# A change to a kernel

A Trainium2 kernel in Tile. Each change is traced through the code before it is run; then its result is given, and at the end why.

## The inputs

From the reference program:

~~~python
D_MODEL = 1024
BATCH = 1
SEQ = 1024
DEPTH = 1
GRID_W = 64
CTX_LEN = 256
D_BRANCH = D_MODEL // 2
NA_HEAD_DIM = 64
NA_HEADS = D_BRANCH // NA_HEAD_DIM
WIN_ROWS = 8
WIN_COLS = 16
Q_COLS = 16
BAND_COLS = min(Q_COLS + WIN_COLS, GRID_W)
SHORT_CONV_W = 3
CONF_CONV_W = 31
N_BRANCH = 3
EPS = 1e-6
NEG_INF = -1e30
A_Q = 0 * D_BRANCH
A_K = 1 * D_BRANCH
A_V = 2 * D_BRANCH
A_Z = 3 * D_BRANCH
B_B = 4 * D_BRANCH
B_C = 5 * D_BRANCH
B_V = 6 * D_BRANCH
B_Z = 7 * D_BRANCH
C_GLU = 8 * D_BRANCH
C_Z = 10 * D_BRANCH
GATES = 11 * D_BRANCH
D_IN = GATES + N_BRANCH * D_MODEL
kernel_name = 'hybrid_na_shortconv_conformer_dit'
_drawn_inputs = setup_inputs
def setup_inputs(seed: int = 0) -> dict:
    key = jax.random.key(seed)
    ks = jax.random.split(key, 20)
    def nrm(k, shape, scale):
        return jax.random.normal(k, shape, jnp.float32) * scale
    return {
        'x': nrm(ks[0], (BATCH, SEQ, D_MODEL), 1.0),
        'c': nrm(ks[1], (BATCH, D_MODEL), 1.0),
        'ctx': nrm(ks[2], (BATCH, CTX_LEN, D_MODEL), 1.0),
        'c_ctx': nrm(ks[3], (D_MODEL,), 1.0),
        'norm_g': 1.0 + nrm(ks[4], (DEPTH, D_MODEL), 0.05),
        'w_ada': nrm(ks[5], (DEPTH, D_MODEL, 3 * D_MODEL), D_MODEL ** -0.5),
        'b_ada': nrm(ks[6], (DEPTH, 3 * D_MODEL), 0.02),
        'w_in': nrm(ks[7], (DEPTH, D_MODEL, D_IN), D_MODEL ** -0.5),
        'q_norm_g': 1.0 + nrm(ks[8], (DEPTH, NA_HEAD_DIM), 0.05),
        'k_norm_g': 1.0 + nrm(ks[9], (DEPTH, NA_HEAD_DIM), 0.05),
        'rpb': nrm(ks[10], (DEPTH, NA_HEADS, 2 * WIN_ROWS - 1, 2 * WIN_COLS - 1), 0.1),
        'conv_short_w': nrm(ks[11], (DEPTH, SHORT_CONV_W, D_BRANCH), SHORT_CONV_W ** -0.5),
        'conv_conf_w': nrm(ks[12], (DEPTH, CONF_CONV_W, D_BRANCH), CONF_CONV_W ** -0.5),
        'conv_conf_b': nrm(ks[13], (DEPTH, D_BRANCH), 0.02),
        'ln_conf_g': 1.0 + nrm(ks[14], (DEPTH, D_BRANCH), 0.05),
        'ln_conf_b': nrm(ks[15], (DEPTH, D_BRANCH), 0.02),
        'w_out_a': nrm(ks[16], (DEPTH, D_BRANCH, D_MODEL), D_BRANCH ** -0.5),
        'w_out_b': nrm(ks[17], (DEPTH, D_BRANCH, D_MODEL), D_BRANCH ** -0.5),
        'w_out_c': nrm(ks[18], (DEPTH, D_BRANCH, D_MODEL), D_BRANCH ** -0.5),
        'w_o': nrm(ks[19], (DEPTH, D_MODEL, D_MODEL), D_MODEL ** -0.5),
    }
def setup_inputs(seed=0):
    import zlib
    import numpy as np
    out = dict(_drawn_inputs(seed))
    spreads = {}
    factors = {'ctx': 3.369,
     'q_norm_g': 8.0,
     'k_norm_g': 8.0,
     'rpb': 49.503,
     'conv_conf_b': 8.0,
     'ln_conf_g': 7.172,
     'ln_conf_b': 27.228}
    for name, (base, spread) in spreads.items():
        noise = np.random.default_rng([zlib.crc32(name.encode()), seed]).standard_normal(out[name].shape)
        drawn = base * np.exp(spread * noise) if base else spread * noise
        out[name] = __import__('jax').numpy.asarray(drawn.astype(out[name].dtype))
    for name, factor in factors.items():
        out[name] = (out[name] * factor).astype(out[name].dtype)
    return out
~~~

## The kernel

This version passes the check below.

~~~python
from contextlib import ExitStack
import concourse.bass as bass
import concourse.tile as tile
from concourse import mybir
from concourse._compat import with_exitstack
from concourse.masks import make_identity
F32 = mybir.dt.float32
F32R = mybir.dt.float32r
BF16 = mybir.dt.bfloat16
AF = mybir.ActivationFunctionType
ALU = mybir.AluOpType
AX = mybir.AxisListType
PSUM = bass.MemoryType.PSUM
DRAM = bass.MemoryType.DRAM
P = 128
D = 1024
KT = 8
S = 1024
L = 256
EPS = 1e-6
HD = 64
IMG_W = 48
TYPE_OFF = (0, 288, 672)
MASK_N = 960
MASK_PAD = 1024
WARM = 10
NT = 2
ROWS = 14
LAG = 3
EARLY = 6
RAW1 = 6
CTX_AT = (8, 3, 3, 3)
ZB_AHEAD = 3
LO_POOL, LO_POOL2, W_POOL = (7,), (4, 5, 6, 7), (0, 1, 2, 4, 5, 6)
CTX_ROWS = {0: 1, 1: 2, 2: 3, 3: 4, 4: 5, 5: 6, 6: 7, 7: 7}
@with_exitstack
def tile_hybrid(ctx: ExitStack, tc, x, xT, cx, cond, crow, ng, w_ada, b_ada, wqkv, wz,
                wout, wo, qg, kg, rpbs, mask, cs, cf, cfb, lng, lnb, out):
    nc = tc.nc
    pe, act, dve, pool = nc.tensor, nc.scalar, nc.vector, nc.gpsimd
    cst = ctx.enter_context(tc.tile_pool(name="cst", bufs=1))
    hp_pool = ctx.enter_context(tc.tile_pool(name="hT", bufs=1))
    wp = ctx.enter_context(tc.tile_pool(name="w", bufs=9))
    dram = ctx.enter_context(tc.tile_pool(name="dram", bufs=1, space=DRAM))
    mctx = ExitStack()
    ps_m = mctx.enter_context(tc.tile_pool(name="ps_m", bufs=2, space=PSUM))
    ps_q = mctx.enter_context(tc.tile_pool(name="ps_q", bufs=1, space=PSUM))
    cst.tile([P, 56], F32, name="pad0")
    ident = cst.tile([P, P], F32, name="ident")
    make_identity(nc, ident)
    ones = cst.tile([P, P], F32, name="ones")
    pool.memset(ones, 1.0)
    half_neg = cst.tile([P, 8], F32, name="half_neg")
    pool.memset(half_neg, -0.5)
    def const(src, shape, name):
        t = cst.tile(shape, F32, name=name)
        nc.sync.dma_start(t, src)
        return t
    def rsqrt_mean(dst, ss, n, k):
        pool.tensor_scalar(out=dst, in0=ss, scalar1=1.0 / n, scalar2=EPS, op0=ALU.mult, op1=ALU.add)
        pool.tensor_tensor(out=dst, in0=dst, in1=half_neg[:, :k], op=ALU.pow)
    def split_chunk(src, n, lo_eng, raw=None):
        if raw is None:
            raw = wp.tile([P, 384], F32, tag="wr", name="wr", bufs=3)
            nc.sync.dma_start(raw[:, :n], src)
        hi = wp.tile([P, 384], F32R, tag="wh", name="wh")
        act.copy(hi[:, :n], raw[:, :n])
        lo = wp.tile([P, 384], F32R, tag="wl", name="wl")
        state["lo"] = lo_eng.tensor_tensor(out=lo[:, :n], in0=raw[:, :n], in1=hi[:, :n].bitcast(F32), op=ALU.subtract)
        return hi, lo
    def load_w(src, kts, lo_eng):
        parts = []
        for k0 in range(0, kts, 3):
            n = min(3, kts - k0)
            hi, lo = split_chunk(src[:, k0 * P : (k0 + n) * P], n * P, lo_eng)
            for i in range(n):
                parts.append((hi[:, i * P : (i + 1) * P], lo[:, i * P : (i + 1) * P]))
        return parts
    def mm3(ps, terms):
        n = len(terms)
        for i, (ah, al, bh, bl) in enumerate(terms):
            pe.matmul(ps, ah, bh, start=i == 0, stop=False)
            pe.matmul(ps, ah, bl, start=False, stop=False)
            pe.matmul(ps, al, bh, start=False, stop=i == n - 1)
    def qkv_weights(hp):
        return [split_chunk(wqkv[hp, :, k * 384 : (k + 1) * 384], 384, (dve, pool)[k % 2]) for k in range(KT)]
    vd = [dram.tile([S, P], F32, name=f"vd{i}") for i in range(4)]
    yad = [dram.tile([P, S], F32, name=f"yad{i}") for i in range(4)]
    ud = [dram.tile([P, S], F32, name=f"ud{i}") for i in range(4)]
    zad = [dram.tile([P, S], F32, name=f"zad{i}") for i in range(4)]
    zbd = [dram.tile([P, S], F32, name=f"zbd{i}") for i in range(ZB_AHEAD)]
    ZA, BG, CG, BV, BZ, CA, CGL, CZ, GT = 0, 4, 8, 12, 16, 20, 24, 28, 32
    B512 = [slice(0, 512), slice(512, 1024)]
    state = {}
    qg8 = cst.tile([P, 1], F32, name="qg8")
    kgn = cst.tile([P, 1], F32, name="kgn")
    def qkv(hp, w=None, cts=None, first=(), psc=None, mid=None):
        w = w or qkv_weights(hp)
        qT = a1.tile([P, S], F32, tag="qT", name="qT")
        kT = a1.tile([P, 8, P], F32, tag="kT", name="kT")
        kcT = a1.tile([P, L], F32, tag="kcT", name="kcT")
        tms = []
        def image(ts):
            for t in ts:
                sl = slice(t * P, (t + 1) * P)
                if t < len(first):
                    ps = first[t]
                else:
                    ps = ps_m.tile([P, 512], F32, tag="m", name="ps")
                    mm3(ps[:, :384], [(hcols(0, k, sl), hcols(1, k, sl), w[k][0], w[k][1]) for k in range(KT)])
                tm = a1.tile([P, 256], F32, tag="tm", name="tm", bufs=5)
                raw = a1.tile([P, 384], F32, tag="raw", name="raw", bufs=3)
                act.copy(raw, ps[:, :384])
                norm(raw[:, :256], tm, 4)
                nc.scalar.dma_start(vd[hp][sl, :], raw[:, 256:])
                tms.append(tm)
                if t % 4 == 3:
                    hf = t // 4
                    ps = ps_q.tile([P, 512], F32, tag="q", name="psq")
                    v = ps.rearrange("p (b r c) -> p r b c", b=4, r=8, c=16)
                    for i in range(4):
                        pe.transpose(out=v[:, 2 * i : 2 * i + 2], in_=tms[i][:, :P], identity=ident)
                    act.activation(qT[:, hf * 512 : hf * 512 + 512], ps, AF.Identity, scale=qg8)
                    ps = ps_q.tile([P, 512], F32, tag="q", name="psk")
                    v = ps.rearrange("p (j r c) -> p r j c", j=8, r=8, c=8)
                    for i in range(4):
                        pe.transpose(out=v[:, 2 * i : 2 * i + 2], in_=tms[i][:, P:], identity=ident)
                    act.activation(kT[:, :, hf * HD : hf * HD + HD], ps.rearrange("p (j n) -> p j n", j=8), AF.Identity, scale=kgn)
                    tms.clear()
        def values():
            vb = a1.tile([P, 8, P], F32, tag="vb", name="vb")
            vsrc = vd[hp].rearrange("(r j c) d -> j r c d", r=16, j=8, c=8)
            for j in range(8):
                nc.sync.dma_start(vb[:, j, :], vsrc[j])
            return vb
        def context():
            vc = [a1.tile([P, 2, P], F32R, tag=f"vc{h}", name="vc") for h in range(2)]
            pc = psc or [ps_m.tile([P, 512], F32, tag="m", name="psc"), ps_q.tile([P, 512], F32, tag="q", name="psc")]
            for k in range(KT):
                if cts:
                    cht = cts[k // 2][:, k % 2]
                else:
                    cht = a1.tile([P, 2 * L], F32R, tag="cht", name="cht", bufs=4)
                    nc.sync.dma_start(cht.bitcast(F32), chd[k])
                wh, wl = w[k][0][:, 128:384], w[k][1][:, 128:384]
                for t in range(2):
                    o = pc[t][:, :256]
                    a, b = cht[:, t * P : t * P + P], cht[:, L + t * P : L + t * P + P]
                    pe.matmul(o, a, wh, start=k == 0, stop=False)
                    pe.matmul(o, a, wl, start=False, stop=False)
                    pe.matmul(o, b, wh, start=False, stop=k == KT - 1)
            pst_ = ps_q.tile([P, 512], F32, tag="q", name="pskc")
            for t in range(2):
                tm = a1.tile([P, 256], F32, tag="tm", name="tmc", bufs=5)
                raw = a1.tile([P, 384], F32, tag="raw", name="rawc", bufs=3)
                act.copy(raw[:, :256], pc[t][:, :256])
                norm(raw[:, :P], tm[:, :P], 2)
                pe.transpose(out=pst_[:, t * P : (t + 1) * P], in_=tm[:, :P], identity=ident)
                for h in range(2):
                    hs = slice(h * HD, h * HD + HD)
                    hi, lo = vc[h][:, t, hs], vc[h][:, t, HD - h * HD : P - h * HD]
                    src = raw[:, P + h * HD : P + h * HD + HD]
                    act.copy(hi, src)
                    pool.tensor_tensor(out=lo, in0=src, in1=hi.bitcast(F32), op=ALU.subtract)
            act.activation(kcT, pst_[:, :L], AF.Identity, scale=kgn)
            return vc
        if mid:
            image(range(8))
            mid()
            vc = context()
        else:
            image(range(CTX_AT[hp]))
            vc = context()
            image(range(CTX_AT[hp], 8))
        vb = values()
        state[hp] = (qT, kT, kcT, vb, vc)
    def norm(ps, dst, n):
        sq = a1.tile([P, 256], F32, tag="sqh", name="sqh", bufs=1)
        act.activation(sq[:, : n * HD], ps, AF.Square)
        ss = cst.tile([P, 4], F32, tag="ssh", name="ssh", bufs=3)
        dve.tensor_reduce(out=ss[:, :n], in_=sq[:, : n * HD].rearrange("p (h d) -> p h d", d=HD), axis=AX.X, op=ALU.add)
        rsqrt_mean(ss[:, :n], ss[:, :n], HD, n)
        dve.tensor_tensor(out=dst.rearrange("p (h d) -> p h d", d=HD), in0=ps.rearrange("p (h d) -> p h d", d=HD),
                          in1=ss[:, :n].rearrange("p (h o) -> p h o", o=1).broadcast_to([P, n, HD]), op=ALU.mult)
    hlf = [[hp_pool.tile([P, 2, 512], F32R, name=f"ha{k}") for k in range(KT)]]
    def hcols(part, k, sl):
        o = sl.start // 512
        return hlf[o][k][:, part, sl.start - o * 512 : sl.stop - o * 512]
    rp = ctx.enter_context(tc.tile_pool(name="rp", bufs=6, side="right"))
    chd = dram.tile([KT, P, 2 * L], F32, name="chd")
    def tmp(name="tmp"):
        return rp.tile([P, 512], F32, tag="tmp", name=name)
    a1ctx = ExitStack()
    a1 = a1ctx.enter_context(tc.tile_pool(name="a1", bufs=1))
    A_t = cst.tile([P, KT, 2], F32, name="A_t")
    B_t = cst.tile([P, KT, 2], F32, name="B_t")
    def glu(i, load=None):
        for _ in glu_steps(i, load):
            pass
    def glu_steps(i, load=None):
        sg = []
        load = load or (lambda src: load_w(src, KT, pool))
        w = load(wz[CGL + i])
        for b in range(2):
            ps = ps_m.tile([P, 512], F32, tag="m", name="gps")
            mm3(ps, [(w[k][0], w[k][1], hcols(0, k, B512[b]), hcols(1, k, B512[b])) for k in range(KT)])
            t = tmp("flt")
            act.activation(t, ps, AF.Sigmoid)
            sg.append(t)
        yield
        w = load(wz[CA + i])
        for b in range(2):
            ps = ps_m.tile([P, 512], F32, tag="m", name="aps")
            mm3(ps, [(w[k][0], w[k][1], hcols(0, k, B512[b]), hcols(1, k, B512[b])) for k in range(KT)])
            dve.tensor_tensor(out=sg[b], in0=ps, in1=sg[b], op=ALU.mult)
            nc.sync.dma_start(ud[i][:, B512[b]], sg[b])
    with tc.tile_pool(name="st", bufs=1) as st, tc.tile_pool(name="ps_t", bufs=1, space=PSUM) as pst:
        zr = rp.tile([P, 512], F32R, tag="tmp", name="zr")
        dve.tensor_copy(zr, half_neg[:, 0:1].broadcast_to([P, 512]))
        warm = pst.tile([P, 512], F32, tag="t", name="warm", bufs=NT)
        for i in range(WARM):
            pe.matmul(warm, zr[:, :P], zr, start=True, stop=True)
        def row4k(name, dt=F32):
            return st.tile([P, D], dt, tag="row", name=name, bufs=ROWS)
        def four(t):
            return t.rearrange("p (a b n) -> p a b n", a=2, b=2)
        def two(t):
            return t.rearrange("p (a n) -> p a n", a=2)
        cond_t = const(cond, [P, KT, 2], "cond_t")
        sig = cst.tile([P, KT, 2], F32, name="sig")
        act.activation(sig, cond_t, AF.Sigmoid)
        dve.tensor_tensor(out=cond_t, in0=cond_t, in1=sig, op=ALU.mult)
        def silu_rows(i):
            r = row4k("sc1") if i else st.tile([P, D], F32, name="sc")
            for h in range(2):
                ps = pst.tile([P, 512], F32, tag="t", name="c_ps", bufs=NT)
                for k in range(4):
                    pe.transpose(out=ps[:, k * P : k * P + P], in_=cond_t[:, 4 * h + k, i : i + 1].broadcast_to([P, P]), identity=ident)
                if i:
                    act.copy(r[:, B512[h]], ps)
                else:
                    dve.tensor_copy(r[:, B512[h]], ps)
            return four(r)
        def load_w_ada(k):
            ws = []
            for j in (1, 0):
                w = four(hp_pool.tile([P, D], F32, tag=f"hb{7 - 2 * k - j}", name="wada") if 2 * k + j < EARLY else row4k("wada"))
                nc.sync.dma_start(w, four(w_ada[j, k]))
                ws.append(w)
            return ws
        def load_x(src, t, x_):
            nc.sync.dma_start(x_, four(src[t * P : (t + 1) * P, :]))
            return x_
        def normed(xt, eng=dve):
            sq = st.tile([P, 2, 2, 256], BF16, tag="sq", name="sq")
            ss = st.tile([P, 1], F32, tag="ss", name="ss", bufs=2)
            act.activation(sq, xt, AF.Square, accum_out=ss)
            rs = st.tile([P, 1], F32, tag="rs", name="rs", bufs=2)
            rsqrt_mean(rs, ss, D, 1)
            eng.tensor_scalar(out=xt, in0=xt, scalar1=rs, scalar2=None, op0=ALU.mult)
            return xt
        def modulated(k, tiles, i, hi, lo, on=act, sub=dve):
            n = len(tiles) * P
            pt = pst.tile([P, 512], F32, tag="t", name="xT_ps", bufs=NT)
            for j, xt in enumerate(tiles):
                pe.transpose(out=pt[:, j * P : (j + 1) * P], in_=xt[:, k // 4, k % 4 // 2, k % 2 * P : k % 2 * P + P], identity=ident)
            a, b = A_t[:, k, i : i + 1], B_t[:, k, i : i + 1]
            act.activation(hi, pt[:, :n], AF.Identity, bias=b, scale=a)
            xh = st.tile([P, 512], F32, tag="xh", name="xh", bufs=3)
            if on is act:
                act.activation(xh[:, :n], pt[:, :n], AF.Identity, bias=b, scale=a)
            else:
                dve.tensor_scalar(out=xh[:, :n], in0=pt[:, :n], scalar1=a, scalar2=b, op0=ALU.mult, op1=ALU.add)
            sub.tensor_tensor(out=lo, in0=xh[:, :n], in1=hi.bitcast(F32), op=ALU.subtract)
        sc = silu_rows(0)
        ng_t = const(ng, [P, KT], "ng_t")
        b_t = const(b_ada, [P, 24], "b_t")
        b1 = cst.tile([P, KT], F32, name="b1")
        pool.tensor_scalar(out=b1, in0=b_t[:, 8:16], scalar1=1.0, scalar2=None, op0=ALU.add)
        x0 = [load_x(x, t, four(a1.tile([P, D], F32, tag=("qT", "kT", "vb")[t], name="xt")) if t < 3 else four(row4k("xt"))) for t in range(4)]
        wa = [load_w_ada(0)]
        scx = silu_rows(1)
        first = [ps_m.tile([P, 512], F32, tag="m", name="ps") for t in range(2)]
        first += [pst.tile([P, 512], F32, tag="k", name="ps", bufs=3) for t in range(3)]
        first.append(ps_q.tile([P, 512], F32, tag="q", name="ps"))
        dx = st.tile([P, KT, 2], F32, name="dx")
        w0 = []
        def image_ada(k):
            junk = st.tile([P, 2, 2, 256], BF16, tag="junk", name="junk", bufs=1)
            da = st.tile([P, 2], F32, tag="da", name="da", bufs=2)
            for j in range(2):
                dve.scalar_tensor_tensor(out=junk, in0=wa[k][j], scalar=1.0, in1=sc, op0=ALU.mult, op1=ALU.mult,
                                         accum_out=da[:, j : j + 1])
            dve.tensor_scalar(out=A_t[:, k, 0:1], in0=da[:, 0:1], scalar1=b1[:, k : k + 1], scalar2=ng_t[:, k : k + 1], op0=ALU.add, op1=ALU.mult)
            state["ada"] = dve.tensor_scalar(out=B_t[:, k, 0:1], in0=da[:, 1:2], scalar1=b_t[:, k : k + 1], scalar2=None, op0=ALU.add)
        def ctx_ada(i):
            k, j = i // 2, i % 2
            w, d = wa[k][j], dx[:, k, j : j + 1]
            if i not in CTX_ROWS:
                junk = st.tile([P, 2, 2, 256], BF16, tag="junk", name="junk", bufs=1)
                dve.scalar_tensor_tensor(out=junk, in0=w, scalar=1.0, in1=scx, op0=ALU.mult, op1=ALU.mult, accum_out=d)
            else:
                pool.tensor_tensor(out=w, in0=w, in1=scx, op=ALU.mult)
                sq = st.tile([P, 2, 2, 256], BF16, tag="sq", name="sq")
                act.activation(sq, w, AF.Identity, accum_out=d)
        image_ada(0)
        for xt in x0:
            normed(xt)
        x1, lo_ins = [], []
        def outer(k, ts):
            for t in ts:
                o, sl = first[t][:, :384], slice(t * P, t * P + P)
                pe.matmul(o, hcols(0, k, sl), w0[k][0], start=k == 0, stop=False)
                pe.matmul(o, hcols(0, k, sl), w0[k][1], start=False, stop=False)
                pe.matmul(o, hcols(1, k, sl), w0[k][0], start=False, stop=k == KT - 1)
        hlf.append([])
        def second(k):
            hlf[1].append(hp_pool.tile([P, 2, 512], F32R, tag=f"hb{k}", name=f"hb{k}"))
            modulated(k, x1, 0, hcols(0, k, slice(512, 768)), hcols(1, k, slice(512, 768)), act, (dve, pool)[k in LO_POOL2])
            outer(k, (4, 5))
        for k in range(KT):
            raw = tmp("wraw")[:, :384]
            nc.sync.dma_start(raw, wqkv[0, :, k * 384 : k * 384 + 384])
            w0.append(split_chunk(None, 384, (dve, pool)[k in W_POOL], raw))
            if k:
                wa.append(load_w_ada(k))
                image_ada(k)
            modulated(k, x0, 0, hcols(0, k, B512[0]), hcols(1, k, B512[0]), act, (dve, pool)[k in LO_POOL])
            outer(k, range(4))
            lo_ins.append(state["lo"].ins)
            with tc.issue_after(lo_ins[-1]):
                for i in range(2 * KT):
                    if CTX_ROWS.get(i) == k:
                        ctx_ada(i)
            if k == 1:
                x1 += [normed(load_x(x, t, four(row4k("xt")))) for t in (4, 5)]
            if k >= LAG:
                second(k - LAG)
        for k in range(KT - LAG, KT):
            second(k)
        with tc.issue_after(state["ada"].ins):
            for i in range(2 * KT):
                if i not in CTX_ROWS:
                    ctx_ada(i)
        qg_t = const(qg, [P, 1], "qg_t")
        kg_t = const(kg, [P, 1], "kg_t")
        dve.tensor_scalar(out=qg8, in0=qg_t, scalar1=HD ** -0.5, scalar2=None, op0=ALU.mult)
        dve.tensor_scalar(out=kgn, in0=kg_t, scalar1=-1.0, scalar2=None, op0=ALU.mult)
        def rest_image():
            x1 = [normed(load_x(x, t, four(row4k("xt")))) for t in (6, 7)]
            for k in range(KT):
                modulated(k, x1, 0, hcols(0, k, slice(768, S)), hcols(1, k, slice(768, S)), (act, dve)[k % 4 > 0])
        rest_image()
        xc = [normed(load_x(cx, t, four(row4k("xt"))), (dve, pool)[t]) for t in range(2)]
        pool.tensor_tensor(out=A_t[:, :, 1], in0=dx[:, :, 0], in1=b1, op=ALU.add)
        pool.tensor_tensor(out=A_t[:, :, 1], in0=A_t[:, :, 1], in1=ng_t, op=ALU.mult)
        pool.tensor_tensor(out=B_t[:, :, 1], in0=dx[:, :, 1], in1=b_t[:, :8], op=ALU.add)
        ch0 = []
        def load_rows(src):
            hi, lo = row4k("ghi", F32R), row4k("glo", F32R)
            for o in range(0, D, 384):
                sl = slice(o, min(o + 384, D))
                raw = wp.tile([P, 384], F32, tag="wr", name="wr", bufs=3)
                n = sl.stop - o
                nc.sync.dma_start(raw[:, :n], src[:, sl])
                act.copy(hi[:, sl], raw[:, :n])
                dve.tensor_tensor(out=lo[:, sl], in0=raw[:, :n], in1=hi[:, sl].bitcast(F32), op=ALU.subtract)
            return [(hi[:, k * P : k * P + P], lo[:, k * P : k * P + P]) for k in range(KT)]
        def context_h():
            for k in range(0, KT, 2):
                c = two(row4k("ch0", F32R))
                for i in range(2):
                    modulated(k + i, xc, 1, c[:, i, :L], c[:, i, L:], dve, pool)
                nc.sync.dma_start(chd[k : k + 2].rearrange("k p n -> p k n"), c.bitcast(F32))
                ch0.append(c)
        def middle():
            g = glu_steps(0, load_rows)
            for c in (0, 1, 0):
                context_h() if c else next(g, None)
        w1raw = []
        for k in range(0, RAW1, 2):
            r = row4k("w1raw")
            nc.sync.dma_start(r[:, :768], wqkv[1, :, k * 384 : k * 384 + 768])
            w1raw += [r[:, :384], r[:, 384:768]]
        qkv(0, w0, ch0, first, [pst.tile([P, 512], F32, tag="k", name="psc", bufs=3) for _ in range(2)], middle)
        w1 = [split_chunk(wqkv[1, :, k * 384 : k * 384 + 384], 384, (dve, pool)[k % 2], w1raw[k] if k < RAW1 else None)
              for k in range(KT)]
    with tc.tile_pool(name="at", bufs=1, reuse_waits="tile") as at, \
            tc.tile_pool(name="ps_s", bufs=1, space=PSUM) as ps_s, \
            tc.tile_pool(name="ps_p", bufs=2, space=PSUM) as ps_p:
        mk = []
        mka = at.tile([P, 2, MASK_PAD], BF16, name="mka")
        for hf in range(2):
            m = mka[:, hf]
            for i in range(3):
                o, n = TYPE_OFF[i], (288, 384, 288)[i]
                mt_ = tmp("mt_")
                nc.sync.dma_start(mt_[:, :n], mask[hf, :, o : o + n])
                act.copy(m[:, o : o + n], mt_[:, :n])
            mk.append(m)
        qlz = []
        for h in range(2):
            t = at.tile([P, S], F32R, name=f"qlz{h}")
            pool.memset(t[HD - h * HD : P - h * HD].bitcast(F32), 0.0)
            qlz.append(t)
        pbuf = []
        for i in range(4):
            t = at.tile([P, 768], F32, name=f"pbuf{i}")
            pad = t[:, :512].rearrange("p (j m) -> p j m", j=4)
            pool.memset(pad[:, :, 96:] if i % 2 == 0 else pad[:, :, :32], 0.0)
            pbuf.append(t)
        def stacks(hp, h):
            qT, kT, kcT, vb, vc = state[hp]
            hs = slice(h * HD, h * HD + HD)
            os = slice(HD - h * HD, P - h * HD)
            qd = at.tile([P, S], F32R, tag=f"qd{h}", name="qd")
            ql = qlz[h]
            ks = at.tile([P, 8, P], F32R, tag=f"ks{h}", name="ks")
            kc = at.tile([P, L], F32R, tag=f"kc{h}", name="kc")
            vs = at.tile([P, 8, P], F32R, tag=f"vs{h}", name="vs")
            dve.tensor_copy(qd[hs], qT[hs])
            dve.tensor_copy(qd[os], qT[hs])
            dve.tensor_tensor(out=ql[hs], in0=qT[hs], in1=qd[hs].bitcast(F32), op=ALU.subtract)
            act.copy(kc[hs], kcT[hs])
            dve.tensor_tensor(out=kc[os], in0=kcT[hs], in1=kc[hs].bitcast(F32), op=ALU.subtract)
            act.copy(ks[hs], kT[hs])
            dve.tensor_tensor(out=ks[os], in0=kT[hs], in1=ks[hs].bitcast(F32), op=ALU.subtract)
            act.copy(vs[:, :, hs], vb[:, :, hs])
            pool.tensor_tensor(out=vs[:, :, os], in0=vb[:, :, hs], in1=vs[:, :, hs].bitcast(F32), op=ALU.subtract)
            return qd, ql, ks, kc, vs, vc[h]
        def attend(hp):
            ya = at.tile([P, 16, 64], F32, tag="ya", name="ya", bufs=1)
            for h in range(2):
                head = 2 * hp + h
                qd, ql, ks, kc, vs, vc = stacks(hp, h)
                hs = slice(h * HD, h * HD + HD)
                os = slice(HD - h * HD, P - h * HD)
                vt = []
                for hf in range(2):
                    v = at.tile([P, 12, IMG_W], F32, tag="vimg", name="vimg", bufs=2)
                    nc.sync.dma_start(v, rpbs[head, :, 4 - 4 * hf : 16 - 4 * hf])
                    vt.append(v)
                for cb in range(4):
                    j0, j1 = max(0, 2 * cb - 1), min(8, 2 * cb + 3)
                    n = j1 - j0
                    ty = (0, 1, 1, 2)[cb]
                    jj = j0 - (2 * cb - 1)
                    pts = []
                    for hf in range(2):
                        bias = at.tile([P, 384], F32, tag="bias", name="bias", bufs=3)
                        bv = bias[:, : n * 96].rearrange("p (j r c) -> p j r c", j=n, r=12)
                        iv = vt[hf][:, :, jj * 8 : (jj + n) * 8].rearrange("p r (j c) -> p j r c", j=n)
                        mv = mk[hf][:, TYPE_OFF[ty] : TYPE_OFF[ty] + n * 96].rearrange("p (j r c) -> p j r c", j=n, r=12)
                        pool.tensor_tensor(out=bv, in0=mv, in1=iv, op=ALU.subtract)
                        sl = ps_s.tile([P, 512], F32, tag="sl", name="sl")
                        sc = ps_s.tile([P, 512], F32, tag="sc", name="sc")
                        qs = slice(hf * 512 + cb * P, hf * 512 + cb * P + P)
                        rs = slice(hf * 32, hf * 32 + 96)
                        slv = sl[:, : n * 96].rearrange("p (j m) -> p j m", j=n)
                        pe.matmul(sc[:, :L], qd[:, qs], kc, start=True, stop=False)
                        pe.matmul(sc[:, :L], ql[:, qs], kc, start=False, stop=True)
                        pe.matmul(slv, qd[:, qs], ks[:, j0:j1, rs], start=True, stop=False)
                        pe.matmul(slv, ql[:, qs], ks[:, j0:j1, rs], start=False, stop=True)
                        mn = cst.tile([P, 4], F32, tag="mn", name="mn", bufs=4)
                        dve.tensor_reduce(out=mn[:, 0:1], in_=sc[:, :L], axis=AX.X, op=ALU.min)
                        pt = pbuf[(cb % 2) * 2 + hf]
                        pl = pt[:, :512].rearrange("p (j m) -> p j m", j=4)[:, :n, rs]
                        dve.tensor_tensor_reduce(pl, slv, bias[:, : n * 96].rearrange("p (j m) -> p j m", j=n),
                                                 1.0, mn[:, 0:1], ALU.add, ALU.min, mn[:, 1:2])
                        act.activation(pt[:, 512:768], sc[:, :L], AF.Exp, bias=mn[:, 1:2], scale=-1.0, accum_out=mn[:, 2:3])
                        act.activation(pl, pl, AF.Exp, bias=mn[:, 1:2], scale=-1.0, accum_out=mn[:, 3:4])
                        dve.tensor_tensor(out=mn[:, 0:1], in0=mn[:, 2:3], in1=mn[:, 3:4], op=ALU.add)
                        dve.reciprocal(out=mn[:, 0:1], in_=mn[:, 0:1])
                        dve.tensor_scalar(out=pl, in0=pl, scalar1=mn[:, 0:1], scalar2=None, op0=ALU.mult)
                        dve.tensor_scalar(out=pt[:, 512:768], in0=pt[:, 512:768], scalar1=mn[:, 0:1], scalar2=None, op0=ALU.mult)
                        pts.append(pt)
                    chunks = [(c * P, vs[:, j0 + c, :]) for c in range(n)] + [(512 + t * P, vc[:, t, :]) for t in range(2)]
                    py = ps_s.tile([P, 512], F32, tag="py", name="py")
                    for g in range(0, n + 2, 2):
                        m = min(2, n + 2 - g)
                        pp = ps_p.tile([P, 512], F32, tag="pp", name="pp")
                        for c in range(m):
                            o = chunks[g + c][0]
                            for hf in range(2):
                                pe.transpose(out=pp[:, c * 256 + hf * P : c * 256 + hf * P + P],
                                             in_=pts[hf][:, o : o + P], identity=ident)
                        ph = at.tile([P, 512], F32R, tag="ph", name="ph", bufs=3)
                        act.copy(ph[:, : m * 256], pp[:, : m * 256])
                        plo = at.tile([P, 512], F32R, tag="plo", name="plo", bufs=3)
                        dve.tensor_tensor(out=plo[:, : m * 256], in0=pp[:, : m * 256], in1=ph[:, : m * 256].bitcast(F32), op=ALU.subtract)
                        for c in range(m):
                            a = chunks[g + c][1]
                            cs_ = slice(c * 256, c * 256 + 256)
                            pe.matmul(py[:, :256], a, ph[:, cs_], start=g + c == 0, stop=False)
                            pe.matmul(py[:, :256], a, plo[:, cs_], start=False, stop=g + c == n + 1)
                    yl = at.tile([P, 256], F32, tag="yl", name="yl", bufs=2)
                    act.copy(yl[hs], py[os, :256])
                    dve.tensor_tensor(out=ya[hs, :, cb * 16 : cb * 16 + 16],
                                      in0=py[hs, :256].rearrange("p (r c) -> p r c", c=16),
                                      in1=yl[hs].rearrange("p (r c) -> p r c", c=16), op=ALU.add)
            nc.sync.dma_start(yad[hp], ya.rearrange("p r c -> p (r c)"))
        def silu_out(ct, dst):
            w = load_w(wz[ct], KT, pool)
            for b in range(2):
                ps = ps_m.tile([P, 512], F32, tag="m", name="zaps")
                mm3(ps, [(w[k][0], w[k][1], hcols(0, k, B512[b]), hcols(1, k, B512[b])) for k in range(KT)])
                t = tmp("flt")
                act.activation(t, ps, AF.Sigmoid)
                dve.tensor_tensor(out=t, in0=ps, in1=t, op=ALU.mult)
                nc.sync.dma_start(dst[:, B512[b]], t)
        for hp in range(4):
            attend(hp)
            if hp < 3:
                qkv(hp + 1, w1 if hp == 0 else None)
            if hp < 3:
                glu(hp + 1)
        for i in range(4):
            silu_out(ZA + i, zad[i])
        for i in range(ZB_AHEAD):
            silu_out(BZ + i, zbd[i])
        ahead = {}
        for dm in range(2):
            w = load_w(wz[GT + KT + dm], KT, pool)
            ahead[1, dm] = []
            for b in range(2):
                ps = ps_m.tile([P, 512], F32, tag="m", name="gps")
                mm3(ps, [(w[k][0], w[k][1], hcols(0, k, B512[b]), hcols(1, k, B512[b])) for k in range(KT)])
                t = tmp("gsig")
                act.activation(t, ps, AF.Sigmoid)
                ahead[1, dm].append(t)
    mctx.close()
    a1ctx.close()
    bp = ctx.enter_context(tc.tile_pool(name="bp", bufs=1, reuse_waits="tile"))
    ps_x = ctx.enter_context(tc.tile_pool(name="ps_x", bufs=6, space=PSUM, reuse_waits="tile"))
    ps_l = ctx.enter_context(tc.tile_pool(name="ps_l", bufs=2, space=PSUM, reuse_waits="tile"))
    cnt = [0]
    def zproj(ct):
        w = load_w(wz[ct], KT, pool if ct % 2 else dve)
        banks = []
        for b in range(2):
            ps = ps_x.tile([P, 512], F32, tag="x", name="zps")
            sl = slice(b * 512, b * 512 + 512)
            mm3(ps, [(w[k][0], w[k][1], hcols(0, k, sl), hcols(1, k, sl)) for k in range(KT)])
            banks.append(ps)
        return banks
    def silu(ps):
        t = tmp("sg")
        act.activation(t, ps, AF.Sigmoid)
        dve.tensor_tensor(out=t, in0=ps, in1=t, op=ALU.mult)
        return t
    def split(hi, lo, src, eng):
        act.copy(hi, src)
        eng.tensor_tensor(out=lo, in0=src, in1=hi.bitcast(F32), op=ALU.subtract)
    def big(name, n=S, dt=F32):
        return bp.tile([P, n], dt, tag="big", name=name, bufs=24)
    def ytile(name):
        return big(name, dt=F32R)
    cf_t = const(cf, [P, 4, 31], "cf_t")
    cfb_t = const(cfb, [P, 4], "cfb_t")
    lng_t = const(lng, [P, 4], "lng_t")
    lnb_t = const(lnb, [P, 4], "lnb_t")
    cs_t = const(cs, [P, 4, 3], "cs_t")
    cst.tile([P, 16], F32, name="pad1")
    onesr = cst.tile([P, P], F32R, name="onesr")
    cst.tile([P, 112], F32, name="pad2")
    act.copy(onesr, ones)
    cv = []
    def conv_steps():
        for i in range(4):
            u = big("upad", 1056)
            pool.memset(u[:, 0:15], 0.0)
            pool.memset(u[:, 1039:1056], 0.0)
            nc.sync.dma_start(u[:, 15:1039], ud[i])
            y = big(f"cv{i}")
            cv.append(y)
            dve.tensor_scalar(out=y, in0=u[:, 0:S], scalar1=cf_t[:, i, 0:1], scalar2=cfb_t[:, i : i + 1], op0=ALU.mult, op1=ALU.add)
            yield
            for j in range(1, 31):
                dve.scalar_tensor_tensor(out=y, in0=u[:, j : j + S], scalar=cf_t[:, i, j : j + 1], in1=y, op0=ALU.mult, op1=ALU.add)
                yield
    conv = conv_steps()
    def conv_step(n):
        for _ in range(n):
            next(conv, None)
    gate = cst.tile([P, KT], F32, name="gate")
    cr = big("cr")
    nc.sync.dma_start(cr, crow[0:1, :].broadcast_to([P, D]))
    crs = big("crs")
    act.activation(crs, cr, AF.Sigmoid)
    pool.tensor_tensor(out=crs, in0=crs, in1=cr, op=ALU.mult)
    for k in range(KT):
        gw = big("gw")
        nc.sync.dma_start(gw, w_ada[2, k])
        dve.tensor_tensor_reduce(gw, gw, crs, 1.0, 0.0, ALU.mult, ALU.add, gate[:, k : k + 1])
    dve.tensor_tensor(out=gate, in0=gate, in1=b_t[:, 16:24], op=ALU.add)
    mt = [None] * KT
    mfin = []
    def merge(br, ys):
        for dm in range(KT):
            gs = ahead.get((br, dm))
            if gs is None:
                g = zproj(GT + br * KT + dm)
            w = load_w(wout[br, dm], 4, dve if dm % 2 else pool)
            if br == 1:
                mt[dm] = big("mt")
                conv_step(8)
            if gs is None:
                gs = []
                for b in range(2):
                    t = tmp("gsig")
                    act.activation(t, g[b], AF.Sigmoid)
                    gs.append(t)
            for b in range(2):
                sl = B512[b]
                ps = ps_x.tile([P, 512], F32, tag="x", name="ops")
                mm3(ps, [(w[k][0], w[k][1], ys[k][0][:, sl], ys[k][1][:, sl]) for k in range(4)])
                if br == 1:
                    dve.tensor_tensor(out=mt[dm][:, sl], in0=ps, in1=gs[b], op=ALU.mult)
                else:
                    dve.tensor_tensor(out=gs[b], in0=ps, in1=gs[b], op=ALU.mult)
                    (pool if br == 0 else dve).tensor_tensor(out=mt[dm][:, sl], in0=mt[dm][:, sl], in1=gs[b], op=ALU.add)
            if br == 2:
                mh = big("mh", dt=F32R)
                ml = big("ml", dt=F32R)
                for b in range(2):
                    split(mh[:, B512[b]], ml[:, B512[b]], mt[dm][:, B512[b]], dve)
                mfin.append((mh, ml))
    yb_s = []
    for i in range(4):
        u = big("bu", 1026)
        pool.memset(u[:, 0:1], 0.0)
        pool.memset(u[:, 1025:1026], 0.0)
        conv_step(4)
        c = zproj(CG + i)
        cc = []
        for b in range(2):
            t = tmp("cg")
            act.copy(t, c[b])
            cc.append(t)
        conv_step(4)
        v = zproj(BV + i)
        for b in range(2):
            dve.tensor_tensor(out=u[:, 1 + b * 512 : 513 + b * 512], in0=v[b], in1=cc[b], op=ALU.mult)
        y = big("by")
        dve.tensor_scalar(out=y, in0=u[:, 0:S], scalar1=cs_t[:, i, 0:1], scalar2=None, op0=ALU.mult)
        for j in (1, 2):
            dve.scalar_tensor_tensor(out=y, in0=u[:, j : j + S], scalar=cs_t[:, i, j : j + 1], in1=y, op0=ALU.mult, op1=ALU.add)
        conv_step(4)
        g = zproj(BG + i)
        for b in range(2):
            dve.tensor_tensor(out=y[:, B512[b]], in0=g[b], in1=y[:, B512[b]], op=ALU.mult)
        conv_step(4)
        if i >= ZB_AHEAD:
            z = zproj(BZ + i)
        yh, yl_ = ytile("ybh"), ytile("ybl")
        for b in range(2):
            if i < ZB_AHEAD:
                t = tmp("zb")
                nc.sync.dma_start(t, zbd[i][:, B512[b]])
            else:
                t = silu(z[b])
            pool.tensor_tensor(out=t, in0=t, in1=y[:, B512[b]], op=ALU.mult)
            split(yh[:, B512[b]], yl_[:, B512[b]], t, dve)
        yb_s.append((yh, yl_))
    merge(1, yb_s)
    conv_step(200)
    def ltmp(name):
        return bp.tile([P, 512], F32, tag="ltmp", name=name, bufs=2)
    def col_sums(src_fn):
        res = []
        for b in range(2):
            ps = ps_l.tile([P, 512], F32, tag="l", name="sums")
            for i in range(4):
                s = src_fn(i, b)
                hi = bp.tile([P, 512], F32R, tag="lnh", name="lnh", bufs=2)
                lo = bp.tile([P, 512], F32R, tag="lnl", name="lnl", bufs=2)
                split(hi, lo, s, dve)
                pe.matmul(ps, onesr, hi, start=i == 0, stop=False)
                pe.matmul(ps, onesr, lo, start=False, stop=i == 3)
            res.append(ps)
        return res
    sums = col_sums(lambda i, b: cv[i][:, B512[b]])
    for b in range(2):
        for i in range(4):
            dve.scalar_tensor_tensor(out=cv[i][:, B512[b]], in0=sums[b], scalar=-1.0 / 512, in1=cv[i][:, B512[b]], op0=ALU.mult, op1=ALU.add)
    def square(i, b):
        t = ltmp("sq")
        act.activation(t, cv[i][:, B512[b]], AF.Square)
        return t
    sums = col_sums(square)
    var = cst.tile([P, KT], F32, name="var")
    for b in range(2):
        for t in range(4):
            j = ltmp("junk")
            dve.tensor_tensor_reduce(j[:, :P], sums[b][:, t * P : (t + 1) * P], ident, 1.0, 0.0, ALU.mult, ALU.add,
                                     var[:, b * 4 + t : b * 4 + t + 1])
    rsqrt_mean(var, var, 512, KT)
    for b in range(2):
        ps = ps_l.tile([P, 512], F32, tag="l", name="rstd")
        for t in range(4):
            j = ltmp("diag")
            dve.tensor_scalar(out=j[:, :P], in0=ident, scalar1=var[:, b * 4 + t : b * 4 + t + 1], scalar2=None, op0=ALU.mult)
            pe.matmul(ps[:, t * P : (t + 1) * P], ones, j[:, :P], start=True, stop=True)
        for i in range(4):
            c = cv[i][:, B512[b]]
            dve.tensor_tensor(out=c, in0=ps, in1=c, op=ALU.mult)
            dve.tensor_scalar(out=c, in0=c, scalar1=lng_t[:, i : i + 1], scalar2=lnb_t[:, i : i + 1], op0=ALU.mult, op1=ALU.add)
            t = ltmp("lsg")
            act.activation(t, c, AF.Sigmoid)
            pool.tensor_tensor(out=c, in0=c, in1=t, op=ALU.mult)
    ya_s = []
    for i in range(4):
        ya, za_ = big("yain"), big("zain")
        nc.sync.dma_start(ya, yad[i])
        nc.sync.dma_start(za_, zad[i])
        yh, yl_ = ytile("yah"), ytile("yal")
        for b in range(2):
            pool.tensor_tensor(out=ya[:, B512[b]], in0=za_[:, B512[b]], in1=ya[:, B512[b]], op=ALU.mult)
            split(yh[:, B512[b]], yl_[:, B512[b]], ya[:, B512[b]], dve)
        ya_s.append((yh, yl_))
    merge(0, ya_s)
    ys = []
    for i in range(4):
        z = zproj(CZ + i)
        yh, yl_ = ytile("ych"), ytile("ycl")
        for b in range(2):
            t = silu(z[b])
            pool.tensor_tensor(out=t, in0=t, in1=cv[i][:, B512[b]], op=ALU.mult)
            split(yh[:, B512[b]], yl_[:, B512[b]], t, dve)
        ys.append((yh, yl_))
    merge(2, ys)
    for dm in range(KT):
        w = load_w(wo[dm], KT, pool if dm % 2 else dve)
        xr = big("xr")
        nc.sync.dma_start(xr, xT[dm])
        for b in range(2):
            ps = ps_x.tile([P, 512], F32, tag="x", name="fin")
            sl = B512[b]
            mm3(ps, [(w[k][0], w[k][1], mfin[k][0][:, sl], mfin[k][1][:, sl]) for k in range(KT)])
            o = tmp("o")
            dve.scalar_tensor_tensor(out=o, in0=ps, scalar=gate[:, dm : dm + 1], in1=xr[:, sl], op0=ALU.mult, op1=ALU.add)
            nc.sync.dma_start(out[dm, :, sl], o)
def _mask():
    import numpy as np
    m = np.zeros((2, P, MASK_N), np.float32)
    for hf in range(2):
        for ty, cb in enumerate((0, 1, 3)):
            j0, j1 = max(0, 2 * cb - 1), min(8, 2 * cb + 3)
            r = np.arange(8)[:, None] + 8 * hf
            kr = np.arange(12)[None, :] + 4 * hf
            rs = np.clip(r - 4, 0, 8)
            okr = (kr >= rs) & (kr < rs + 8)
            c = np.arange(16)[:, None] + 16 * cb
            kc = np.arange(j0 * 8, j1 * 8)[None, :]
            st = np.clip(c - 8, 0, 48)
            okc = ((kc >= st) & (kc < st + 16)).reshape(16, j1 - j0, 8)
            ok = okr[:, None, None, :, None] & okc[None, :, :, None, :]
            n = (j1 - j0) * 96
            m[hf, :, TYPE_OFF[ty] : TYPE_OFF[ty] + n] = np.where(ok, 0.0, 1e30).reshape(P, n)
    return m
def arrays(i):
    import numpy as np
    a = {n: np.asarray(v) for n, v in i.items()}
    c = np.ascontiguousarray
    w_in, w_ada = a["w_in"][0], a["w_ada"][0]
    x = a["x"][0]
    rp = np.pad(a["rpb"][0], ((0, 0), (4, 5), (8, 9)))
    sh, sr, sc = rp.strides
    rp = np.lib.stride_tricks.as_strided(rp[:, 7:, 15:], (8, 8, 16, 16, IMG_W), (sh, -sr, -sc, sr, sc))
    return {
        "x": c(x),
        "xT": c(x.T).reshape(KT, P, S),
        "cx": c(a["ctx"][0]),
        "cond": c(np.stack([a["c"][0], a["c_ctx"]], -1).reshape(KT, P, 2).transpose(1, 0, 2)),
        "crow": c(a["c"].reshape(1, D)),
        "ng": c(a["norm_g"][0].reshape(KT, P).T),
        "w_ada": c(w_ada.T).reshape(3, KT, P, D),
        "b_ada": c(a["b_ada"][0].reshape(24, P).T),
        "wqkv": c(w_in[:, :1536].reshape(KT, P, 3, 4, P).transpose(3, 1, 0, 2, 4)).reshape(4, P, KT * 384),
        "wz": c(w_in[:, 1536:].reshape(KT, P, 56, P).transpose(2, 1, 0, 3)).reshape(56, P, D),
        "wout": c(np.stack([a[n][0] for n in ("w_out_a", "w_out_b", "w_out_c")])
                  .reshape(3, 4, P, KT, P).transpose(0, 3, 2, 1, 4)).reshape(3, KT, P, 512),
        "wo": c(a["w_o"][0].reshape(KT, P, KT, P).transpose(2, 1, 0, 3)).reshape(KT, P, D),
        "qg": c(np.tile(a["q_norm_g"][0], 2).reshape(P, 1)),
        "kg": c(np.tile(a["k_norm_g"][0], 2).reshape(P, 1)),
        "rpbs": c(rp).reshape(8, P, 16, IMG_W),
        "mask": _mask(),
        "cs": c(a["conv_short_w"][0].reshape(3, 4, P).transpose(2, 1, 0)),
        "cf": c(a["conv_conf_w"][0].reshape(31, 4, P).transpose(2, 1, 0)),
        "cfb": c(a["conv_conf_b"][0].reshape(4, P).T),
        "lng": c(a["ln_conf_g"][0].reshape(4, P).T),
        "lnb": c(a["ln_conf_b"][0].reshape(4, P).T),
    }
def build(ins):
    import concourse.bacc as bacc
    nc = bacc.Bacc("TRN2", target_bir_lowering=False, num_devices=1, dynamic_dma_scratch_size=1024)
    aps = {n: nc.dram_tensor(f"in_{n}", v.shape, F32, kind="ExternalInput").ap() for n, v in ins.items()}
    out = nc.dram_tensor("out_0", (KT, P, S), F32, kind="ExternalOutput").ap()
    with tile.TileContext(nc, schedule_with_timeline_sim=True) as tc:
        tile_hybrid(tc, **aps, out=out)
    return nc
def kernel(**inputs):
    from concourse.bass_utils import run_bass_kernel_spmd
    import numpy as np
    ins = arrays(inputs)
    nc = build(ins)
    r = run_bass_kernel_spmd(nc, [{f"in_{n}": v for n, v in ins.items()}], core_ids=[0])
    return np.ascontiguousarray(r.results[0]["out_0"].reshape(D, S).T).reshape(1, S, D)
~~~

## The check

Each version is built for the chip and then run in the instruction-level simulator with its race detector on. The run must end, and the outputs must be finite and agree with the reference within bounds. A version can fail by a data race, a semaphore race, a deadlock, NaN or inf, wrong values, a read of memory that it has not written, or a refusal by the build. The simulator fills memory that was never written with NaN and refuses most reads of bytes that still belong to an earlier tile. Tile gives a tile its slot at its first write; tiles of one tag take their slots in the order in which the code first writes them, while other ready work may be reordered; a deadlock over slots is found when the kernel is built.

## Change 1, to the kernel above

~~~diff
--- before.py
+++ after.py
@@ -552,7 +552,7 @@
         act.copy(hi, src)
         eng.tensor_tensor(out=lo, in0=src, in1=hi.bitcast(F32), op=ALU.subtract)
     def big(name, n=S, dt=F32):
-        return bp.tile([P, n], dt, tag="big", name=name, bufs=24)
+        return bp.tile([P, n], dt, tag="big", name=name, bufs=20)
     def ytile(name):
         return big(name, dt=F32R)
     cf_t = const(cf, [P, 4, 31], "cf_t")
@@ -567,7 +567,7 @@
     cv = []
     def conv_steps():
         for i in range(4):
-            u = big("upad", 1056)
+            u = bp.tile([P, 1152], F32, tag="u", name="upad", bufs=4)
             pool.memset(u[:, 0:15], 0.0)
             pool.memset(u[:, 1039:1056], 0.0)
             nc.sync.dma_start(u[:, 15:1039], ud[i])
@@ -627,7 +627,7 @@
                 mfin.append((mh, ml))
     yb_s = []
     for i in range(4):
-        u = big("bu", 1026)
+        u = bp.tile([P, 1152], F32, tag="u", name="bu", bufs=4)
         pool.memset(u[:, 0:1], 0.0)
         pool.memset(u[:, 1025:1026], 0.0)
         conv_step(4)
~~~

### Trace

1. Hunks in order.
 - `big`: tag "big" in `bp` goes from 24 slots to 20. No user of it is now wider than 1024 floats.
 - `conv_steps`: `upad` leaves "big" for a new tag "u", `[P, 1152]` F32, 4 slots. Indices into it are unchanged (0:15, 15:1039, 1039:1056).
 - Branch B loop: `bu` also moves to "u", with the same indices (0:1, 1:1025, 1025:1026).

2. Space. A slot is as wide as the tag's widest tile. Before: 24 × 1056 × 4 = 101376 bytes per partition. After: 20 × 4096 + 4 × 4608 = 81920 + 18432 = 100352 bytes. The total shrinks by 1024 bytes, so the pool still fits.

3. Bounds and written bytes in "u". The widest conv read is `u[:, j : j + S]` at j=30, columns 30 to 1053. The memsets write 0:15 and 1039:1056, and the DMA writes 15:1039. `bu` is read to column 1025 (j=2), also written. Columns past 1056 are never read. Nothing unwritten is touched.

4. Does the "u" tag block with 4 slots? Each conv channel takes 31 `next` calls, and each B trip makes 16. So `upad0` comes at step 1, `upad1` at step 32 (trip i=1), `upad2` at step 63 (trip i=3), and `upad3` at step 94 inside `merge(1, yb_s)`. First-write order is bu0, upad0, bu1, upad1, bu2, bu3, upad2, upad3. bu2 needs bu0 to go, which happens once `by0` is formed; bu3 can follow bu1 or upad0. Every release hangs on earlier code alone, so this tag drains.

5. "big" at the start: cr, crs and eight gw make 10, all finished once `gate` is formed. They need no later tile.

6. "big" through the B loop, last trip: cv0, cv1, cv2, six earlier ybh/ybl, by3, ybh3, ybl3 = 12. That fits in 20.

7. "big" through `merge(1, yb_s)`: at dm=7 the eight yb tiles are still read by `mm3`, all four cv exist, and `mt[dm] = big("mt")` brings the eighth mt. 8 + 4 + 8 = 20, exactly the slots available. With upad moved out this just fits, and it may be what the number 20 was sized for. Afterwards the yb tiles go, leaving cv 4 + mt 8 = 12.

8. "big" in the `ya_s` loop: each trip takes `ya, za_ = big("yain"), big("zain")`, then `yh, yl_ = ytile("yah"), ytile("yal")`.
 - i=0: 12 + 4 = 16; yain and zain then go, leaving 14.
 - i=1: 14 + 4 = 18, then 16.
 - i=2: 16 + 4 = 20, then 18.
 - i=3: 18 + yain + zain = 20, and yah3 and yal3 still need slots, which makes 22.

9. Can reordering bring 22 down to 20? zain3 is read only by the two `pool.tensor_tensor(out=ya[:, B512[b]], in0=za_...)`. The b=1 multiply touches different columns from the b=0 split and does not need yah3, so zain3 may be freed and its slot given to yah3. Then yal3 needs one. Its first write is `eng.tensor_tensor(out=lo, in0=src, in1=hi.bitcast(F32), ...)`, with src in yain3 and hi in yah3. That instruction reads both, so neither can be released before it. The minimum is 4 + 8 + 6 + yain3 + yah3 + yal3 = 21, one over.

10. Could another holder leave early?
 - yah0..2 and yal0..2 are read by `merge(0, ya_s)` up to dm=7. Each of its `mm3` groups also reads k=3, which is yah3/yal3, and the 6 "x" banks cannot hold all 16 output groups.
 - The mt tiles are updated in that merge and read again in `merge(2, ys)`.
 - The cv tiles are last read by `pool.tensor_tensor(out=t, in0=t, in1=cv[i]...)` after merge 0. That t is in tag "tmp" (6 slots), queued behind merge 0's 16 gsig tiles. Those are released only after the `ops` banks complete, which needs yal3. The first six gsig tiles fill the tag and stop.
 - ych/ycl come later in "big" order and free nothing.
 So the wait closes on itself: yal3 needs a slot, and every slot's release needs yal3.

11. Correction to step 7: fitting merge 1 exactly does not settle the tag, because its peak is now at i=3 of the A branch. With 24 slots the 22 fitted. The new "u" slots cannot serve "big" tiles.

12. Forecast: space, bounds and the "u" rotation hold. The shortage in "big" is independent of the schedule, 21 tiles that must coexist against 20 slots, so the build should find a deadlock over slots before any value is computed.

Verdict before the run: it deadlocks (chance of passing: 3 in 100).

### Result

The version deadlocked.

~~~text
DeadlockException: Deadlock detected!
Tile yal_8556 (needed by I-8559, InstTensorTensor from kernel.py::553) is waiting for a slot of tag 'big' of pool 'bp' (bufs=20); all of that tag's slots are held by cv0_6415, cv1_6898, cv2_7396, cv3_7790, mt_7493, mt_7542, mt_7659, mt_7780, mt_7906, mt_8027, mt_8148, mt_8269, yah_8519, yah_8531, yah_8543, yah_8555, yain_8551, yal_8520, yal_8532, yal_8544.
Tile zps_8923 (needed by I-8924, InstMatmult from kernel.py::82) is waiting for a slot of tag 'x' of pool 'ps_x' (bufs=6); all of that tag's slots are held by ops_8647, ops_8662, ops_8761, ops_8776, ops_8875, ops_8890.
Tile wh_9027 (needed by I-9028, InstTensorCopy from kernel.py::67) is waiting for a slot of tag 'wh' (without tag= or offset=, a tile's tag is its name) of pool 'w' (bufs=9); all of that tag's slots are held by wh_8639, wh_8753, wh_8867, wh_8907, wh_8913, wh_8919, wh_8975, wh_8981, wh_9021.
Tile wr_9093 (needed by I-9094, InstDMACopy from kernel.py::65) is waiting for a slot of tag 'wr' (without tag= or offset=, a tile's tag is its name) of pool 'w' (bufs=3); all of that tag's slots are held by wr_9025, wr_9031, wr_9087.
If the tiles on a line above must be live at the same time, raise bufs= for their tag or give some of them another tag.
  line 806, in kernel: nc = build(ins)
  line 799, in build: with tile.TileContext(nc, schedule_with_timeline_sim=True) as tc:
~~~

## Trying a fix

Steps 8 to 10 found this: `yal_8556`, in the last trip of the `ya_s` loop, finds all 20 "big" slots held, `yain_8551` among them. The repair tried here takes the staging pair out of "big"; the four "u" slots are idle after `conv_step(200)`, so no space is added.

~~~diff
--- before.py
+++ after.py
@@ -711,5 +711,5 @@
     ya_s = []
     for i in range(4):
-        ya, za_ = big("yain"), big("zain")
+        ya, za_ = [bp.tile([P, S], F32, tag="u", name=n, bufs=4) for n in ("yain", "zain")]
         nc.sync.dma_start(ya, yad[i])
         nc.sync.dma_start(za_, zad[i])
~~~

"big" then peaks at 4 cv + 8 mt + 8 yah/yal = 20, and "u" holds two staging pairs; the total stays 100352 bytes. The risk is `merge(2, ys)`: at dm=3, 8 ych/ycl + 5 mt + 8 mh/ml = 21. There `ml` can wait while the products and additions of dm 4 to 7 run ahead and free ych/ycl, since none of them needs `ml`. A pass is likely. Chance of passing: 84 in 100.

The patched version passed the check.

The run confirms that "big" at 20 and "u" at 4 suffice with the staging pair moved; the patched version was not run on a chip. The patch cures the fault for the check. The third yain/zain pair can be loaded only once slots of "u" come back. By count, moving yain alone would also do, because zain can leave before yal is written; this is untested. "peaks at" 20 holds for the `ya_s` loop alone: in plain order `merge(2, ys)` asks for 24 at dm=6.

## Why change 1 failed

The rule, as "The check" above states, is that a tile takes its slot at its first write; a slot comes back only once its tile's last access is done. Before the change "big" had 24 slots, which covered both the staging pair and the split's hi and lo even in plain code order, so no early release was needed there.

On a chip. The build stops while the instructions are being ordered, so no program exists and nothing reaches a chip.

The trace in hindsight. The forecast was right. Steps 8 and 9 decided it: 22 in plain order, 21 at least, against 20. Step 11 goes too far when it puts the tag's peak at i=3 of the A branch. That holds for tiles that must coexist, but in the plain order of the code `merge(2, ys)` reaches 24 at dm=6: 14 mh/ml, mt6 and mt7, and 8 ych/ycl. A waiting mh or ml tile there does no harm, since the `mm3` groups that free ych/ycl need no new "big" tile; the patched version passes with 20 slots. Recounted, 12 in step 6, 20 in step 7 and 16, 18, 20, 22 in step 8 all hold. Step 7's remark that 20 "may be what the number 20 was sized for" is a guess, and the verdict does not rest on it. Step 4 names only bu0 as making room for bu2; upad0 or bu1 could free a slot for it too, which leaves that step's conclusion standing. The first result bears out step 10's answer about an early release: six ops tiles hold 'x'. That message does not list the "tmp" tag that step 10 also names; it shows zps_8923 stopped on 'x'.

To carry over. When a change lowers `bufs` of a shared tag, recount the live tiles at every phase, including tiles held across a whole merge. What decides is the tiles that must coexist: a plain-order count above `bufs` does no harm where the later first write can wait for a release that does not need it. Count a split's source, hi and lo as live together.
